# A change to a kernel

A Trainium2 kernel in raw Bass. Each change is traced through the code before it is run; then its result is given, and at the end why.

## The inputs

From the reference program:

~~~python
D_MODEL = 1024
BATCH = 1
SEQ = 512
DEPTH = 1
DEC_BATCH = 1
DEC_SEQ = 32
PAST_LEN = 512
CHUNK = 64
LEFT_CHUNKS = 8
BAND_LEFT = LEFT_CHUNKS * CHUNK
BAND = BAND_LEFT + CHUNK
N_HEADS_A = 8
HEAD_DIM_A = 64
D_ATTN = N_HEADS_A * HEAD_DIM_A
REL_CLIP = 128
N_REL = REL_CLIP + CHUNK
N_HEADS_B = 8
HEAD_DIM_B = 64
D_RWKV = N_HEADS_B * HEAD_DIM_B
DECAY_RANK = 64
ICLR_RANK = 64
GATE_RANK = 128
SHIFT_COLS = 3 * D_RWKV + DECAY_RANK + ICLR_RANK + GATE_RANK
N_BRANCH = 2
PROJ_COLS = 3 * D_ATTN + SHIFT_COLS + N_BRANCH * D_MODEL
D_FF = -(-8 * D_MODEL // (3 * 256)) * 256
RMS_EPS = 1e-6
GN_EPS = 64e-5
NEG_INF = -1e30
kernel_name = 'chunk_hybrid_stream_step'
_drawn_inputs = setup_inputs
def setup_inputs(seed: int = 0) -> dict:
    key = jax.random.key(seed)
    ks = iter(jax.random.split(key, 40))
    nrm = lambda shape, s: jax.random.normal(next(ks), shape, jnp.float32) * s
    W = min(BAND_LEFT, PAST_LEN)
    return {
        'x_prompt': nrm((BATCH, SEQ, D_MODEL), 1.0),
        'x_sample': nrm((DEC_BATCH, DEC_SEQ, D_MODEL), 1.0),
        'cache_attn_k': nrm((DEPTH, DEC_BATCH, W, N_HEADS_A, HEAD_DIM_A), 1.0),
        'cache_attn_v': nrm((DEPTH, DEC_BATCH, W, N_HEADS_A, HEAD_DIM_A), 1.0),
        'state_wkv': nrm((DEPTH, DEC_BATCH, N_HEADS_B, HEAD_DIM_B, HEAD_DIM_B), 0.5),
        'state_shift': nrm((DEPTH, DEC_BATCH, SHIFT_COLS), 1.0),
        'c_prompt': nrm((BATCH, D_MODEL), 1.0),
        'c_sample': nrm((DEC_BATCH, D_MODEL), 1.0),
        'w_ada': nrm((DEPTH, D_MODEL, 6 * D_MODEL), 0.5 * D_MODEL ** -0.5),
        'b_ada': nrm((DEPTH, 6 * D_MODEL), 0.02),
        'g_norm': 1.0 + nrm((DEPTH, 2, D_MODEL), 0.05),
        'w_in': nrm((DEPTH, D_MODEL, PROJ_COLS), D_MODEL ** -0.5),
        'rel_bias': nrm((DEPTH, N_HEADS_A, N_REL), 0.5),
        'mu': jax.random.uniform(next(ks), (DEPTH, SHIFT_COLS), jnp.float32),
        'w0': nrm((DEPTH, D_RWKV), 0.5),
        'w_decay_up': nrm((DEPTH, DECAY_RANK, D_RWKV), 0.5 * DECAY_RANK ** -0.5),
        'a0': nrm((DEPTH, D_RWKV), 0.5),
        'w_iclr_up': nrm((DEPTH, ICLR_RANK, D_RWKV), 0.5 * ICLR_RANK ** -0.5),
        'w_rg_up': nrm((DEPTH, GATE_RANK, D_RWKV), GATE_RANK ** -0.5),
        'k_k': 0.85 + nrm((DEPTH, D_RWKV), 0.1),
        'k_a': 1.0 + nrm((DEPTH, D_RWKV), 0.1),
        'r_k': nrm((DEPTH, N_HEADS_B, HEAD_DIM_B), 0.1),
        'gn_g': 1.0 + nrm((DEPTH, D_RWKV), 0.05),
        'gn_b': nrm((DEPTH, D_RWKV), 0.02),
        'w_out_attn': nrm((DEPTH, D_ATTN, D_MODEL), D_ATTN ** -0.5),
        'w_out_rwkv': nrm((DEPTH, D_RWKV, D_MODEL), D_RWKV ** -0.5),
        'w_out': nrm((DEPTH, D_MODEL, D_MODEL), D_MODEL ** -0.5),
        'w_ffn_in': nrm((DEPTH, D_MODEL, 2 * D_FF), D_MODEL ** -0.5),
        'w_ffn_out': nrm((DEPTH, D_FF, D_MODEL), D_FF ** -0.5),
        'g_final': 1.0 + nrm((D_MODEL,), 0.05),
    }
def setup_inputs(seed=0):
    import zlib
    import numpy as np
    out = dict(_drawn_inputs(seed))
    spreads = {}
    factors = {'cache_attn_k': 5.523,
     'cache_attn_v': 4.749,
     'state_wkv': 2.713,
     'state_shift': 3.541,
     'rel_bias': 5.99,
     'gn_g': 8.0,
     'gn_b': 41.46}
    for name, (base, spread) in spreads.items():
        noise = np.random.default_rng([zlib.crc32(name.encode()), seed]).standard_normal(out[name].shape)
        drawn = base * np.exp(spread * noise) if base else spread * noise
        out[name] = __import__('jax').numpy.asarray(drawn.astype(out[name].dtype))
    for name, factor in factors.items():
        out[name] = (out[name] * factor).astype(out[name].dtype)
    return out
~~~

## The kernel

This version passes the check below. Parts that the changes do not touch are left out, as marked.

~~~python
from contextlib import ExitStack, contextmanager
import concourse.bass as bass
from concourse import mybir
F32 = mybir.dt.float32
F32R = mybir.dt.float32r
ACT = mybir.ActivationFunctionType
ALU = mybir.AluOpType
AX = mybir.AxisListType.X
P = 128
KAPPA = 0.6065306597126334
RMS_EPS, GN_EPS, KK_MIN, NEG = 1e-6, 64e-5, 1e-24, -1e30
class Chain:
# ... lines 13 to 20 left out
        before = self.base + self.n
# ... lines 22 to 26 left out
def build(nc, x_prompt, x_sample, cache_k, cache_v, state_wkv, state_shift, c_prompt, c_sample, w_ada, b_ada,
# ... lines 28 to 31 left out
    T, D = x_prompt.shape[1:]
    TS = x_sample.shape[1]
    L = 64
    PAD = 4
    S0 = T + PAD
    W = S0 + TS
    H = W // 2
    KD = D // P
# ... lines 40 to 44 left out
    FF = w_ffn_out.shape[1]
    FT = FF // P
# ... lines 47 to 53 left out
    UC = 2048
    NSEC = 3
    PERS, HH, HL, XT, RAW, HI, LO, ZS, E = 16512, 20224, 37760, 55296, 72832, 89216, 105600, 121984, 152736
# ... lines 57 to 61 left out
    with ctx:
        def sem(name):
            return ctx.enter_context(nc.semaphore(name))
        at = lambda name, shape, offset, dt=F32: nc.alloc_sbuf_tensor_at(name, shape, dt, offset=offset)
        KS = TT + 1
        WB = 4 * W
# ... lines 68 to 83 left out
        w_raw = at("w_raw", [P, 2, UC], RAW)
        w_hi, w_lo = at("w_hi", [P, 2, UC], HI, F32R), at("w_lo", [P, 2, UC], LO, F32R)
# ... lines 86 to 133 left out
        kcT = at("kcT", [P, T], HH + 15456)
        stv = at("stv", [P, HP, DH], HL + 12288)
        four = [at(n, [P, HP, TS], HL + 13312 + 512 * i) for i, n in enumerate(
# ... lines 137 to 150 left out
        HK, QB = KD // 2, KD // 2 * P
        TSUM, TFF, TOP = E + 26304, ZS + FT * WB, E + 35072
# ... lines 153 to 173 stand in the diff
        def act_hi(c):
            if c < KD:
                return (hh, hl)[c // 4][:, 2 * (c % 4), :]
# ... lines 177 to 179 left out
            return (hh, hl)[(c - 14) // 4][:, 2 * ((c - 14) % 4) + 1, :]
        ps = ctx.enter_context(nc.psum_tensor("ps", [P, 8, 512], F32))
        def pair(q):
# ... lines 183 to 188 stand in the diff
        g_d = nc.dram_tensor("g_d", [2 * KD + HP, P, W], F32, kind="Internal").ap()
        CP, CS_, GN_, BADA = 0, KD, 2 * KD, 4 * KD
        MU = N1
        SSH = MU + ZT
        W0, A0, KKc, KAc, RKc, GG, GB = [SSH + ZT + HP * i for i in range(7)]
        SH1, SCL1, GT1, SH2, SCL2, GT2 = [KD * i for i in range(6)]
# ... lines 195 to 199 left out
        tile_mm, pair_free = sem("tile_mm"), sem("pair_free")
# ... lines 201 to 203 left out
        c_in, c_tr, par_tr, xt_mm, xt_free, xd_mm, xd_free = [sem(n) for n in (
            "c_in", "c_tr", "par_tr", "xt_mm", "xt_free", "xd_mm", "xd_free")]
        diag_done, mod0_ready, h_f32, hh_done, hl_done, sh_ev, x0_in = [sem(n) for n in (
            "diag_done", "mod0_ready", "h_f32", "hh_done", "hl_done", "sh_ev", "x0_in")]
        ada_used, late_used, ada_copied, ada_tr, mod_set, mod_ready = [sem(n) for n in (
            "ada_used", "late_used", "ada_copied", "ada_tr", "mod_set", "mod_ready")]
        sq_done, ss_mm, var_ready, rstd_ready = sem("sq_done"), sem("ss_mm"), sem("var_ready"), sem("rstd_ready")
        hi_done, lo_done, unit_mm = sem("hi_done"), sem("lo_done"), sem("unit_mm")
        spilled, x_back = sem("spilled"), sem("x_back")
        ktok_mm, vtok_mm, ktok_ev, vtok_ev, vtok_out, oah_done = [sem(n) for n in (
# ... lines 214 to 235 left out
        y_mm, y_done, mean_mm, yc_done, ysq, var_mm, var8, rs8, gate_mm, ob_f32, obh_done, ob_done = [
            sem(n) for n in ("y_mm", "y_done", "mean_mm", "yc_done", "ysq", "var_mm", "var8", "rs8", "gate_mm", "ob_f32", "obh_done", "ob_done")]
        mg_f32, mgh_done, mg_done, ah_done, act_done = [sem(n) for n in (
# ... lines 239 to 246 stand in the diff
        g_used, x_last = sem("g_used"), sem("x_last")
        g_in, g_out = ada_in[3:6], ada_in[6:8]
        rg_ev, rg_out, gb_added, wrg_in = c_tr, x_in, par_tr, rb_in
# ... lines 250 to 257 left out
        NWO, NUP, NDN = D // UW, FT, 2 * KD
# ... lines 259 to 262 left out
        U_WO = U_OB + NO
        U_UP = U_WO + NWO
# ... lines 265 to 273 stand in the diff
            return max(0, min(NLATE, -(-NLATE * (u - 1) // 10)))
        T_QKV = 1
# ... lines 276 to 279 left out
        T_UP = T_WO + 2 * NWO
        T_DN = T_UP
        T_Y = T_DN + KD
# ... lines 283 to 286 left out
        TILES = [(t * P, P) for t in range(TT)] + [(S0, TS)]
        BACK = list(range(2 * KD))
        NT, NR_ = HP * TT, 2 * HP
        part = [slice(0, DH), slice(DH, P)]
# ... lines 291 to 312 left out
        def head_at(p, after, late=0):
# ... lines 314 to 362 left out
        def two_by_two(eng, first, n, body):
            end = first + n - n % 2
            if end > first:
                with eng.Fori(0, n // 2) as twice:
                    body(twice * 2 + first, first % 2)
                    body(twice * 2 + (first + 1), (first + 1) % 2)
            if n % 2:
                body(end, end % 2)
        @block.sync
        def _(sp):
# ... lines 373 to 410 left out
            for i in range(3, U_MG):
                sp.wait_ge(lo_done, i - 1)
# ... lines 413 to 419 left out
            def gates_out(u):
                for m in range(2):
                    n = 2 * (u - U_MG) + m
                    sp.wait_ge(pair_free, T_MG + n)
# ... lines 424 to 428 left out
            def wide_columns(w, i, half):
                sp.wait_ge(lo_done, i - 1)
# ... lines 431 to 433 left out
            for i in range(U_MG, U_OA):
                sp.wait_ge(lo_done, i - 1)
# ... lines 436 to 442 left out
            sp.wait_ge(lo_done, U_OA)
# ... lines 444 to 467 left out
            def outw(i):
                sp.wait_ge(lo_done, i - 1)
                columns(w_out, (i - U_WO) * UW, i % 2)
            for n in range(5, len(BACK)):
                gate_back(n)
                if n in (6, 12, 15):
                    outw(U_WO + (6, 12, 15).index(n))
            sp.wait_ge(unit_mm, U_WO)
# ... lines 476 to 479 left out
            def up(i, s):
                sp.wait_ge(lo_done, i - 1)
                for b in range(2):
                    sp.dma_start(slot(s, 0, 8)[:, :, b * P:b * P + P],
                                 w8(w_ffn_in)[:, :, bass.ds(i * P + (b * FF - U_UP * P), P)]).then_inc(raw_in[s], 16)
            def up_blocks(i, s):
                for m, b in enumerate((1, 0)):
# ... lines 487 to 493 stand in the diff
                sp.wait_ge(lo_done, i - 1)
                up_blocks(i, i % 2)
            two_by_two(sp, U_ST + 2, NST - 2, up_later)
            wd = w_ffn_out[0].rearrange("(k p) c -> p k c", p=P)
            dn = lambda s, a, b: w_raw[:, s, 0:KDN * P].rearrange("p (k c) -> p k c", k=KDN)[:, a:b, :]
            def down_load(m, j):
                s = (U_DN + j) % 2
                for a, b in ((0, KDN // 2), (KDN // 2, KDN)):
# ... lines 502 to 508 stand in the diff
                    sp.wait_ge(lo_done, m * 2 + (U_DN - NST + j - 1))
                    down_load(m, j)
            for t, (_, rows) in enumerate(TILES):
# ... lines 512 to 522 left out
        def _(pool):
# ... lines 524 to 532 left out
            def low(i, s, cols=UC):
                pool.wait_ge(hi_done, i + 1)
                if not isinstance(i, int) or i >= 2:
                    pool.wait_ge(unit_mm, i - 1)
                pool.tensor_tensor(w_lo[:, s, 0:cols], w_raw[:, s, 0:cols], w_hi[:, s, 0:cols].bitcast(F32),
                                   ALU.subtract).then_inc(lo_done, 1)
# ... lines 539 to 604 left out
            pool.wait_ge(unit_mm, U_OA)
# ... lines 606 to 647 left out
            pool.wait_ge(hi_done, U_OB + 2)
            pool.tensor_tensor(x_lo[:, :], w_raw[:, (U_OB + 1) % 2, :], x_hi[:, :].bitcast(F32), ALU.subtract)\
                .then_inc(lo_done, 1)
            def token_low(c):
                pool.wait_ge(th_done, TH + c + 1)
                pool.tensor_tensor(tl[:, :, c, :], tq[:, c % 2, :, :], th[:, :, c, :].bitcast(F32), ALU.subtract)\
                    .then_inc(tl_done, 1)
            for i in range(U_WO, U_UP + 1):
                low(i, i % 2)
                if i >= U_WO + 2:
# ... lines 658 to 676 stand in the diff
            rows = lambda ap: ap.rearrange("(t p) -> t p", p=P)
            at = 0
            for v, done in ((c_prompt[0], c_in), (c_sample[0], c_in), (g_norm[0].rearrange("i d -> (i d)"), rows_in),
# ... lines 680 to 690 left out
            for t, (_, rows_) in enumerate(TILES):
# ... lines 692 to 704 left out
            def high(i, s, cols=UC):
                act.wait_ge(raw_in[s], i * 16 + (32 - 16 * s))
                if not isinstance(i, int) or i >= 2:
                    act.wait_ge(unit_mm, i - 1)
                act.activation(w_hi[:, s, 0:cols], w_raw[:, s, 0:cols], ACT.Copy).then_inc(hi_done, 1)
            high(0, 0)
            act.wait_ge(mod0_ready, 1)
            act.wait_ge(xd_free, 2)
            for k in range(KD):
                act.activation(hh[:, k, 0:H], xn[:, k, 0:H], ACT.Copy, scale=gsc[:, 0, k, 0:1]).then_inc(hh_done, 1)
            high(1, 1)
            act.wait_ge(xd_free, 4)
            for k in range(KD):
                act.activation(hh[:, k, H:S0], xn[:, k, H:S0], ACT.Copy, scale=gsc[:, 0, k, 0:1])
                act.activation(hh[:, k, S0:W], xn[:, k, S0:W], ACT.Copy, scale=gsc[:, 0, k, 1:2]).then_inc(hh_done, 1)
# ... lines 720 to 722 left out
            act.activation(hh[:, :, T:T + 2], mod[:, SH1:SH1 + KD, :], ACT.Copy).then_inc(hh_done, 1)
            act.wait_ge(ext_made, 1)
            act.dma_start(ext_d, rbx[:, 0:EXT]).then_inc(ext_out, 16)
            def projected(n, q, dst, done, count, func=ACT.Identity, scale=1.0):
                act.wait_ge(done, count)
                if n >= 2:
                    act.wait_ge(pair_free, n - 1)
                b, c = 2 * q + 1, shc[:, n % 2, :]
                act.activation(c, ps[:, b, T - H:T - H + 2], ACT.Copy, scale=scale).then_inc(sh_ev, 1)
# ... lines 732 to 734 left out
                return act.activation(dst[:, S0:W], ps[:, b, S0 - H:H], func, bias=c[:, 1:2], scale=scale)\
                    .then_inc(pair_free, 1)
# ... lines 737 to 741 left out
            def v_store(t):
                c0, rows_ = TILES[t]
                act.wait_ge(vtok_ev, t + 1)
# ... lines 745 to 886 left out
            def a_attn(u):
# ... lines 888 to 896 left out
                if p == A_PV[2]:
                    act.wait_ge(kct_mm, hp + 1)
                    act.activation(kcT[:, :], ps[:, 7, :], ACT.Copy).then_inc(kct_ev, 1)
                if p == 31:
                    act.wait_ge(o_ev, hp * KS + KS)
                    act.activation(oah[:, hp, :], oaT[:, hp, :], ACT.Copy).then_inc(oah_done, 1)
# ... lines 903 to 949 left out
            act.activation(x_hi[:, :], w_raw[:, s, :], ACT.Copy).then_inc(hi_done, 1)
# ... lines 951 to 955 left out
            for m in range(HP):
                act.wait_ge(ob_f32, m + 1)
                act.activation(obh[:, m, :], sqy[m][:, :], ACT.Copy).then_inc(obh_done, 1)
            for k in range(KD):
                act.wait_ge(mg_f32, k + 1)
                act.activation(mgh[:, k, :], mt1[:, k, :], ACT.Copy).then_inc(mgh_done, 1)
                if k == KD // 2 - 1:
                    high(U_WO, U_WO % 2)
            def tile2(k):
                act.wait_ge(h_f32, k + 1)
                act.activation(hh[:, k, :], tmp_a[:, k % 2, :], ACT.Copy).then_inc(hh_done, 1)
                if k >= 2:
                    act.wait_ge(ss_mm, k - 1)
                act.activation(sq_a[:, k % 2, :], xT[:, k, :], ACT.Square).then_inc(sq_done, 1)
# ... lines 970 to 986 stand in the diff
                    tile2(2 * i - 1)
# ... lines 988 to 1021 stand in the diff
            LAST = NPR * (NST - 1)
            def down_high(i, s):
                act.wait_ge(raw_in[s], i * 16 + (32 - 16 * s))
                if isinstance(i, int) and i < U_DN + 2:
                    act.wait_ge(prod_mm, PROD + LAST + (3, 7)[i - U_DN])
                else:
# ... lines 1028 to 1050 stand in the diff
            for t, (_, rows_) in enumerate(TILES):
                act.wait_ge(yt_mm, t + 1)
                if t:
# ... lines 1054 to 1059 left out
        def _(dve):
# ... lines 1061 to 1066 left out
            dve.memset(ps[:, 5, T - H:S0 - H], 0.0)
            link(dve.memset(xT[:, :, T:S0], 0.0))
            for t, (c0, rows_) in enumerate(TILES):
# ... lines 1070 to 1088 left out
            for h in range(2):
                for k in (0, KD // 2):
                    v = lambda x: x[:, k:k + KD // 2, h * H:(h + 1) * H]
                    tt(v(xn), v(xT), ps[:, 4 + h, 0:H].unsqueeze(1).to_broadcast([P, KD // 2, H]), ALU.mult)\
                        .then_inc(xd_free, 1)
            def norm0():
# ... lines 1095 to 1097 left out
                dve.sem_inc(mod0_ready, 1)
                dve.wait_ge(xd_free, 4)
# ... lines 1100 to 1109 left out
                for k in range(KD):
                    dve.wait_ge(hh_done, KD + k + 1)
                    low_part(k, H, S0, 0)
                    low_part(k, S0, W, 1).then_inc(hl_done, 1)
# ... lines 1114 to 1119 left out
            def half_section(i):
                base = (SCL1, SH1)[i]
                dve.wait_ge(ada_used, 4 * (i + 1))
                dve.tensor_copy(ada_sb[:, :], ps[:, ACC[0], :]).then_inc(ada_copied, 1)
# ... lines 1124 to 1377 left out
            for m in range(HP):
# ... lines 1379 to 1384 left out
                stt(halves(y), pair((m + 1) % 3), -1.0 / DH, halves(y), ALU.mult, ALU.add).then_inc(yc_done, 1)
# ... lines 1386 to 1391 left out
            for m in range(HP + 1):
                if m < HP:
# ... lines 1394 to 1397 left out
                    tt(o[:, :], o[:, :], zs[:, HP + m, 1:W + 1], ALU.add).then_inc(ob_f32, 1)
# ... lines 1399 to 1402 left out
            for i in range(KD):
# ... lines 1404 to 1407 left out
                else:
                    dve.wait_ge(unit_mm, U_OB + i // 4 + 1)
                dve.wait_ge(g_in[n % 3], 16 * (n // 3 + 2))
                tt(halves(g), pair(1 + 2 * (i % 2)), halves(g), ALU.mult).then_inc(pair_free, 1)
                dve.wait_ge(pair_free, T_OB + i)
                tt(mt1[:, i, :], mt1[:, i, :], g, ALU.add).then_inc(mg_f32, 1)
# ... lines 1414 to 1416 left out
                tt(mgl[:, i, :], mt1[:, i, :], mgh[:, i, :].bitcast(F32), ALU.subtract).then_inc(mg_done, 1)
            def residual(q, k, gt):
                g = lambda s: mod[:, bass.ds(k + gt, 1), s:s + 1].rearrange("p a b -> p (a b)")
                xa = xT[:, k, :]
                link(stt(xa[:, 0:H], ps[:, 2 * q, 0:H], g(0), xa[:, 0:H], ALU.mult, ALU.add))
                link(stt(xa[:, H:S0], ps[:, 2 * q + 1, 0:S0 - H], g(0), xa[:, H:S0], ALU.mult, ALU.add))
                return stt(xa[:, S0:W], ps[:, 2 * q + 1, S0 - H:H], g(1), xa[:, S0:W], ALU.mult, ALU.add)
            dve.wait_ge(x_back, 16)
            def token_sums(c):
                if c >= 2:
                    dve.wait_ge(tl_done, TL + c - 1)
                b11, b12, b21, b22 = [tmp_a[:, r, h * H:(h + 1) * H] for r in range(2) for h in range(2)]
                t1, t2, t4, t3 = [tq[:, c % 2, b, :] for b in range(4)]
                tt(t1, b12, b11, ALU.subtract).then_inc(tq_done, 1)
                tt(t3, b12, b22, ALU.subtract).then_inc(tq_done, 1)
                dve.wait_ge(tq_done, TQ + 4 * c + 1)
                tt(t2, b22, t1, ALU.subtract).then_inc(tq_done, 1)
                dve.wait_ge(tq_done, TQ + 4 * c + 3)
                tt(t4, b21, t2, ALU.subtract).then_inc(tq_done, 1)
            for k in range(KD):
# ... lines 1437 to 1439 left out
                else:
                    dve.wait_ge(unit_mm, U_WO + i + 1)
                if k == 0:
                    link(dve.memset(tmp_a[:, :, T + 2:S0], 0.0))
                residual(j, k, GT1).then_inc(pair_free, 1)
                a = tmp_a[:, j, :]
                dve.wait_ge(pair_free, T_WO + k)
                link(sts(a[:, 0:T], xT[:, k, 0:T], gsc[:, 1, k, 0:1], None, ALU.mult))
                link(sts(a[:, S0:W], xT[:, k, S0:W], gsc[:, 1, k, 1:2], None, ALU.mult))
                dve.tensor_copy(a[:, T:T + 2], mod[:, SH2 + k, :]).then_inc(h_f32, 1)
                dve.wait_ge(h_f32, k + 1)
                dve.wait_ge(hh_done, 2 * KD + k + 2)
                tt(hl[:, k, :], a, hh[:, k, :].bitcast(F32), ALU.subtract).then_inc(h2_done, 1)
                if j:
                    token_sums(i)
# ... lines 1455 to 1476 stand in the diff
                dve.wait_ge(ffg, i + (1 - U_UP))
                stt(a[:, 0:T], ff_a[:, 0:T], ff_a[:, T:T + 1], ff_g[:, 0:T], ALU.add, ALU.mult)
                return stt(a[:, S0:W], ff_a[:, S0:W], ff_a[:, T + 1:T + 2], ff_g[:, S0:W], ALU.add, ALU.mult)\
# ... lines 1480 to 1525 stand in the diff
                    residual(j, k2 * 2 + 2 + j, GT2).then_inc(pair_free, 1)
            dve.wait_ge(unit_mm, U_DN - NST + 2 * KD - 2)
            residual(0, KD - 2, GT2).then_inc(pair_free, 1)
            def normed(t):
# ... lines 1530 to 1532 left out
                link(sts(c, c, 1.0 / D, RMS_EPS, ALU.mult, ALU.add))
# ... lines 1534 to 1540 left out
            xa, g = xT[:, KD - 1, :], lambda s: mod[:, GT2 + KD - 1, s:s + 1]
            dve.wait_ge(tile_mm, M_UP + 2)
            stt(xa[:, 0:H], ps[:, 2, 0:H], g(0), xa[:, 0:H], ALU.mult, ALU.add).then_inc(x_last, 1)
            normed(0)
            normed(1)
            dve.wait_ge(unit_mm, U_DN - NST + 2 * KD)
            stt(xa[:, H:S0], ps[:, 3, 0:S0 - H], g(0), xa[:, H:S0], ALU.mult, ALU.add)
            stt(xa[:, S0:W], ps[:, 3, S0 - H:H], g(1), xa[:, S0:W], ALU.mult, ALU.add).then_inc(x_last, 1)
# ... lines 1549 to 1551 left out
        def _(pe):
# ... lines 1553 to 1587 left out
            def ada_flip(sec):
                pe.wait_ge(ada_copied, sec + 2)
# ... lines 1590 to 1592 left out
            def early(n):
                pe.wait_ge(ada_in[n], 16)
                a = n % 4
                if n == 4:
                    pe.wait_ge(ada_copied, 1)
# ... lines 1598 to 1616 left out
            def product(n, q, s, terms, first=True, last=True, ws=None):
                if first and (not isinstance(n, int) or n > 2):
                    pe.wait_ge(pair_free, n - 2)
                hi, lo = ws or (w_hi[:, s, :], w_lo[:, s, :])
                for i, (c, xh, xl) in enumerate(terms):
                    for j, (w, x) in enumerate(((hi, xh), (hi, xl), (lo, xh))):
                        for h in range(2):
                            ins = mm(ps[:, 2 * q + h, 0:H], w[:, c:c + P], x[:, h * H:(h + 1) * H],
                                     first and i == 0 and j == 0, last and i == len(terms) - 1 and j == 2)
                return ins
# ... lines 1627 to 2029 left out
            def first_out():
                pe.wait_ge(lo_done, U_WO + 1)
                for k in range(KD):
                    pe.wait_ge(mg_done, k + 1)
                    for m in range(2):
                        if k == 0:
                            pe.wait_ge(pair_free, T_WO - 2)
# ... lines 2037 to 2040 left out
                        if k == KD - 1:
                            ins.then_inc((tile_mm, unit_mm)[m], 1)
# ... lines 2043 to 2056 left out
            pe.wait_ge(lo_done, U_UP + 1)
            pe.wait_ge(pair_free, T_UP - 1)
            for k in range(KD):
# ... lines 2060 to 2062 left out
                for t, m in enumerate((1, 0)):
                    c = k * UW + m * P
                    for j, (w, x) in enumerate(((w_hi, hh), (w_hi, hl), (w_lo, hh))):
                        for h in range(2):
                            ins = mm(ps[:, 2 * t + h, 0:H], w[:, U_UP % 2, c:c + P],
                                     x[:, k, h * H:(h + 1) * H], k == 0 and j == 0, k == KD - 1 and j == 2)
                    if k == KD - 1:
                        ins.then_inc((tile_mm, unit_mm)[t], 1)
            def seven(i, s):
                odd = lambda h: [[x[:, 2 * c + 1, h * H:(h + 1) * H] for c in range(HK)] for x in (hh, hl)]
# ... lines 2073 to 2091 stand in the diff
            pe.wait_ge(tl_done, TL + HK)
            two_by_two(pe, U_ST, NST, seven)
            def down_terms(part_):
                return [(c * P, act_hi(part_ * KDN + c), al[:, part_ * KDN + c, :]) for c in range(KDN)]
            def down_tile(k, j):
                for part_ in range(2):
# ... lines 2098 to 2111 stand in the diff
            down_tile(KD - 2, 0)
            def turn(t, k0, k1):
                c0, rows_ = TILES[t]
# ... lines 2115 to 2118 left out
            u, n = U_DN - NST + 2 * KD - 2, T_DN + KD - 1
            pe.wait_ge(lo_done, u + 1)
            product(n, 1, 0, down_terms(0), True, False).then_inc(unit_mm, 1)
            pe.wait_ge(lo_done, u + 2)
            for h in range(2):
                for c in range(KDN):
                    hi, lo = act_hi(KDN + c)[:, h * H:(h + 1) * H], al[:, KDN + c, h * H:(h + 1) * H]
                    for j, (w, x) in enumerate(((w_hi, hi), (w_hi, lo), (w_lo, hi))):
                        ins = mm(ps[:, 2 + h, 0:H], w[:, 1, c * P:c * P + P], x, False, c == KDN - 1 and j == 2)
                ins.then_inc((tile_mm, unit_mm)[h], 1)
                if h == 0:
                    pe.wait_ge(pair_free, n - 1)
# ... lines 2131 to 2144 left out
def kernel(**inputs):
# ... lines 2146 to 2154 left out
    T, D = inputs["x_prompt"].shape[1:]
# ... lines 2156 to 2164 left out
~~~

## The check

Each version is built for the chip and then run in the instruction-level simulator with its race detector on. The run must end, and the outputs must be finite and agree with the reference within bounds. A version can fail by a data race, a semaphore race, a deadlock, NaN or inf, wrong values, a read of memory that it has not written, or a refusal by the build. The simulator fills memory that was never written with NaN and refuses most reads of bytes that still belong to an earlier tile.

## Change 1, to the kernel above

~~~diff
--- before.py
+++ after.py
@@ -153,21 +153,16 @@
         a_f, al = at("a_f", [P, FT, W], ZS), at("al", [P, FT, W], ZS, F32R)
         ff_g, ff_a, rest = at("ff_g", [P, W], TFF), at("ff_a", [P, W], TFF + WB + 16), at("rest", [P, 4, H], TFF + 2 * WB + 32)
         tq = at("tq", [P, 2, 4, H], E + 4320)
-        w_sum = at("w_sum", [P, 4, QB], TSUM)
         th, tl = at("th", [P, 4, HK, H], TOP, F32R), at("tl", [P, 4, HK, H], TOP + 4 * HK * 4 * H, F32R)
         ws_hi, ws_lo = at("ws_hi", [P, 7 * QB], HI, F32R), at("ws_lo", [P, 7 * QB], LO, F32R)
         def raw_block(s, m, j):
             return w_raw[:, s, m * KD * P:(m + 1) * KD * P].rearrange("p (c j m) -> p j c m", j=2, m=P)[:, j]
-        def blocks(a, z):
-            return lambda x: x[:, a * QB:z * QB].rearrange("p (c m) -> p c m", m=P)
-        def group_source(s, g):
-            if g == 0:
-                return w_raw[:, s, 0:KD * P].rearrange("p (k m) -> p k m", m=P)
-            if g == 2:
-                return raw_block(s, 1, 1)
-            return w_sum[:, g - 1:g + 1, :].rearrange("p b (c m) -> p (b c) m", m=P)
-        def block_column(p, c):
-            return (2 * c + p) * P if p < 2 else p * QB + c * P
+        def slot_of(x, p):
+            return x[:, p * QB:(p + 1) * QB].rearrange("p (c m) -> p c m", m=P)
+        def block_source(s, p):
+            if p in SUM_BANK:
+                return ps[:, SUM_BANK[p], :].rearrange("p (c m) -> p c m", m=P)
+            return raw_block(s, p // 5, min(p, 1))
         gf_row, rstd2 = at("gf_row", [P, D], 222880), at("rstd2", [P, W], 226976)
         y_sq = at("y_sq", [P, D], TSUM)
         y_sb = [at(f"y_sb{t}", [P, D], TOP + (8768, 12864, 21920, 26016, 30112)[t]) for t in range(KS)]
@@ -183,6 +178,8 @@
             return ps[:, 2 * q:2 * q + 2, 0:H]
         def halves(ap):
             return ap.rearrange("p (h c) -> p h c", h=2)
+        def product_out(s, p):
+            return ps[:, PRODUCT_BANK[p] + (s if p % 2 == 0 else 0), 0:H]
         x_spill = nc.dram_tensor("x_spill", [P, KD, W], F32, kind="Internal").ap()
         ext_d = nc.dram_tensor("ext_d", [NH, EXT], F32, kind="Internal").ap()
         skew_d = nc.dram_tensor("skew_d", [P, NH, EXT], F32, kind="Internal").ap()
@@ -239,8 +236,8 @@
             "mg_f32", "mgh_done", "mg_done", "ah_done", "act_done")]
         h2_done, ffg, act_f32 = [sem(n) for n in ("h2_done", "ffg", "act_f32")]
         tq_done, th_done, tl_done, wsum_done, wshi_done, wslo_done = xt_mm, xd_mm, diag_done, xt_free, ktok_mm, vtok_mm
-        prod_mm, rest_ev, quad_ev, ffg_f32, ffa_f32 = xd_free, ktok_ev, vtok_ev, mod0_ready, ada_copied
-        TQ, TH, TL, WSUM, WSHI, WSLO, PROD, REST, QUAD, FFG, FFA = 5, 1, 5, 5, 5, 5, 4, 5, 5, 1, 4
+        prod_mm, rest_ev, quad_ev, dlo_done, ffa_f32 = xd_free, ktok_ev, vtok_ev, mod0_ready, ada_copied
+        TQ, TH, TL, WSUM, WSHI, WSLO, PROD, REST, QUAD, DLO, FFA = 5, 1, 5, 5, 5, 5, 4, 5, 5, 1, 4
         gf_in, yt_mm, ysq_done, yv, yr, yt_done = [sem(n) for n in (
             "gf_in", "yt_mm", "ysq_done", "yv", "yr", "yt_done")]
         y_out = [sem(f"y_out{q}") for q in range(2)]
@@ -265,9 +262,10 @@
         U_DN = U_UP + NUP
         KDN = FT // 2
         U_ST, NST = U_UP + 1, NUP - 1
-        NPR, NGR = 7, 4
-        FIRST_OF = ((0, 2), (2, 4), (4, 5), (5, 7))
-        GROUP_OF = (0, 0, 1, 1, 2, 3, 3)
+        NPR, NPL, NSM = 7, 3, 4
+        PRODUCT_BANK = (0, 2, 0, 3, 0, 3, 0)
+        SUM_BANK = {2: 4, 3: 5, 4: 6, 6: 7}
+        PLAIN, SUMMED = (0, 1, 5), (2, 3, 4, 6)
         NLATE = (NSEC - 1) * KD
         NFLIP = NSEC + 1
         def late_upto(u):
@@ -487,7 +485,8 @@
                     sp.dma_start(w_raw[:, s, m * KD * P:(m + 1) * KD * P].rearrange("p (k m) -> p k m", k=KD),
                                  w8(w_ffn_in)[:, :, bass.ds(i * P + (b * FF - U_UP * P), P)]).then_inc(raw_in[s], 16)
             def up_later(i, s):
-                sp.wait_ge(wslo_done, i * NGR + (WSLO - (U_ST + 1) * NGR))
+                sp.wait_ge(wsum_done, i * NSM + (WSUM - (U_ST + 1) * NSM))
+                sp.wait_ge(wslo_done, i * NPL + (WSLO - (U_ST + 1) * NPL))
                 up_blocks(i, s)
             up(U_UP, U_UP % 2)
             for i in (U_ST, U_ST + 1):
@@ -502,7 +501,8 @@
                     sp.dma_start(dn(s, a, b), wd[:, j * KDN + a:j * KDN + b, bass.ds(m * P, P)])\
                       .then_inc(raw_in[s], 16)
             for j in range(2):
-                sp.wait_ge(wslo_done, WSLO + NGR * (NST - 1 + j))
+                sp.wait_ge(wsum_done, WSUM + NSM * (NST - 1 + j))
+                sp.wait_ge(wslo_done, WSLO + NPL * (NST - 1 + j))
                 down_load(0, j)
             with sp.Fori(1, KD) as m:
                 for j in range(2):
@@ -658,19 +658,15 @@
                     token_low(i - U_WO - 2)
             token_low(HK - 1)
             def blocks_low(i, s):
-                for g, (a, z) in enumerate(FIRST_OF):
-                    pool.wait_ge(wshi_done, i * NGR + (WSHI + g + 1 - U_ST * NGR))
-                    of = blocks(a, z)
-                    pool.tensor_tensor(of(ws_lo), group_source(s, g), of(ws_hi).bitcast(F32), ALU.subtract)                        .then_inc(wslo_done, 1)
+                for p in PLAIN:
+                    pool.wait_ge(wshi_done, i * NPR + (WSHI + p + 1 - U_ST * NPR))
+                    pool.tensor_tensor(slot_of(ws_lo, p), block_source(s, p), slot_of(ws_hi, p).bitcast(F32), ALU.subtract)                        .then_inc(wslo_done, 1)
             two_by_two(pool, U_ST, NST, blocks_low)
             def down_low(i, s):
                 pool.wait_ge(hi_done, i + (1 - NST))
-                if not isinstance(i, int) or i >= U_DN + 2:
-                    pool.wait_ge(unit_mm, i - (1 + NST))
+                pool.wait_ge(unit_mm, i - (1 + NST))
                 pool.tensor_tensor(w_lo[:, 1 - s, 0:KDN * P], w_raw[:, s, 0:KDN * P],
                                    w_hi[:, 1 - s, 0:KDN * P].bitcast(F32), ALU.subtract).then_inc(lo_done, 1)
-            for i in range(U_DN, U_DN + 2):
-                down_low(i, i % 2)
             two_by_two(pool, U_DN + 2, NDN - 2, down_low)
         @block.scalar
         def _(act):
@@ -970,17 +966,16 @@
             def token_high(c):
                 act.wait_ge(tq_done, TQ + 4 * c + 4)
                 act.activation(th[:, :, c, :], tq[:, c % 2, :, :], ACT.Copy).then_inc(th_done, 1)
-            def blocks_high(i, s, g):
-                a, z = FIRST_OF[g]
-                if g in (0, 2):
+            def block_high(i, s, p):
+                if p in PLAIN:
                     act.wait_ge(raw_in[s], i * 16 + (32 - 16 * s))
                 else:
-                    act.wait_ge(wsum_done, i * 4 + (WSUM + (3, 4)[g // 2] - U_ST * 4))
+                    act.wait_ge(wsum_done, i * NSM + (WSUM + {2: 3, 3: 1, 4: 2, 6: 4}[p] - U_ST * NSM))
                 if isinstance(i, int) and i == U_ST:
-                    act.wait_ge(unit_mm, U_UP + (g >= 2))
+                    act.wait_ge(unit_mm, U_UP + (p >= 4))
                 else:
-                    act.wait_ge(prod_mm, i * NPR + (PROD + z - (U_ST + 1) * NPR))
-                act.activation(blocks(a, z)(ws_hi), group_source(s, g), ACT.Copy).then_inc(wshi_done, 1)
+                    act.wait_ge(prod_mm, i * NPR + (PROD + p + 1 - (U_ST + 1) * NPR))
+                act.activation(slot_of(ws_hi, p), block_source(s, p), ACT.Copy).then_inc(wshi_done, 1)
             for i in range(NWO):
                 high(U_WO + i + 1, (U_WO + i + 1) % 2)
                 if i:
@@ -988,34 +983,38 @@
                     token_high(i - 1)
                 tile2(2 * i)
             tile2(KD - 1)
-            blocks_high(U_ST, U_ST % 2, 0)
             token_high(HK - 1)
+            for p in range(2):
+                block_high(U_ST, U_ST % 2, p)
             act.wait_ge(var_ready, 2)
             act.activation(rstd2[:, :], rstd2[:, :], ACT.Sqrt).then_inc(rstd_ready, 1)
             def gated_silu(i):
-                act.wait_ge(ffg_f32, i + (FFG + 1 - U_UP))
+                act.wait_ge(quad_ev, i * 4 + (QUAD + 12 - U_ST * 4) if not isinstance(i, int) or i > U_UP else QUAD + 4)
                 act.activation(ff_g[:, 0:T], ff_g[:, 0:T], ACT.Silu, bias=ff_g[:, T:T + 1])
                 act.activation(ff_g[:, S0:W], ff_g[:, S0:W], ACT.Silu, bias=ff_g[:, T + 1:T + 2]).then_inc(ffg, 1)
             def kept(i, s, which):
-                p, b = ((0, 0), (2, 2), (3, 0), (4, 3))[which]
+                p = (0, 2, 3, 4)[which]
                 act.wait_ge(prod_mm, i * NPR + (PROD + p + 1 - U_ST * NPR))
-                if which == 1 and not (isinstance(i, int) and i == U_ST):
-                    act.wait_ge(quad_ev, i * 4 + (QUAD + 8 - U_ST * 4))
-                act.activation(rest[:, which, :], ps[:, 4 * (1 - s) + b, 0:H], ACT.Copy).then_inc(rest_ev, 1)
-            blocks_high(U_ST, U_ST % 2, 1)
+                if which < 2:
+                    act.wait_ge(quad_ev, i * 4 + (QUAD + (5, 7)[which] - U_ST * 4))
+                act.activation(rest[:, which, :], product_out(s, p), ACT.Copy).then_inc(rest_ev, 1)
+            for p in range(2, 4):
+                block_high(U_ST, U_ST % 2, p)
             gated_silu(U_UP)
-            for g in (2, 3):
-                blocks_high(U_ST, U_ST % 2, g)
+            for p in range(4, NPR):
+                block_high(U_ST, U_ST % 2, p)
             def up(i, s):
                 kept(i, s, 0)
-                blocks_high(i + 1, 1 - s, 0)
+                block_high(i + 1, 1 - s, 0)
+                block_high(i + 1, 1 - s, 1)
                 kept(i, s, 1)
+                block_high(i + 1, 1 - s, 2)
                 kept(i, s, 2)
-                blocks_high(i + 1, 1 - s, 1)
+                block_high(i + 1, 1 - s, 3)
                 kept(i, s, 3)
-                blocks_high(i + 1, 1 - s, 2)
+                for p in range(4, NPR):
+                    block_high(i + 1, 1 - s, p)
                 gated_silu(i)
-                blocks_high(i + 1, 1 - s, 3)
             up(U_ST, U_ST % 2)
             two_by_two(act, U_ST + 1, NST - 3, up)
             up(U_DN - 2, (U_DN - 2) % 2)
@@ -1028,23 +1027,22 @@
                     act.wait_ge(unit_mm, i - (1 + NST))
                 act.activation(w_hi[:, 1 - s, 0:KDN * P], w_raw[:, s, 0:KDN * P], ACT.Copy).then_inc(hi_done, 1)
             def act_high(c):
-                act.wait_ge(prod_mm, PROD + LAST + (1 if c < KD else 3 if c < 12 else 4 if c < 14 else 6))
+                act.wait_ge(prod_mm, PROD + LAST + (1 if c < KD else 5 if c < 12 else 3 if c < 14 else 7))
                 act.wait_ge(act_f32, c + 1)
                 act.activation(act_hi(c), a_f[:, c, :], ACT.Copy).then_inc(ah_done, 1)
             i, s = U_DN - 1, (U_DN - 1) % 2
             kept(i, s, 0)
-            for c in range(4):
+            for c in range(3):
                 act_high(c)
             kept(i, s, 1)
+            kept(i, s, 2)
             down_high(U_DN, U_DN % 2)
-            kept(i, s, 2)
-            act_high(4)
             kept(i, s, 3)
-            for c in range(5, 8):
+            for c in range(3, 6):
                 act_high(c)
             gated_silu(i)
             down_high(U_DN + 1, (U_DN + 1) % 2)
-            for c in range(8, FT):
+            for c in range(6, FT):
                 act_high(c)
             act.activation(stat[:, 2 * KD - 1:2 * KD], stat[:, 2 * KD - 1:2 * KD], ACT.Sqrt)
             two_by_two(act, U_DN + 2, NDN - 2, down_high)
@@ -1455,22 +1453,26 @@
             dve.wait_ge(ss_mm, KD)
             link(sts(halves(rstd2[:, :]), pair(2), 1.0 / D, RMS_EPS, ALU.mult, ALU.add))
             dve.reciprocal(rstd2[:, :], rstd2[:, :]).then_inc(var_ready, 1)
-            def weight_sums(i, s):
+            def raw_sums(i, s):
                 dve.wait_ge(raw_in[s], i * 16 + (32 - 16 * s))
                 if not (isinstance(i, int) and i == U_ST):
-                    dve.wait_ge(wslo_done, i * NGR + (WSLO - U_ST * NGR))
-                a11, a12, a21, a22 = [raw_block(s, m, j) for m in range(2) for j in range(2)]
-                s1, s2, s4, s3 = [w_sum[:, b, :].rearrange("p (c m) -> p c m", m=P) for b in range(4)]
-                tt(s3, a21, a11, ALU.subtract).then_inc(wsum_done, 1)
-                tt(s1, a21, a22, ALU.add).then_inc(wsum_done, 1)
-                dve.wait_ge(wsum_done, i * 4 + (WSUM + 1 - U_ST * 4))
-                tt(s2, s3, a22, ALU.add).then_inc(wsum_done, 1)
-                dve.wait_ge(wsum_done, i * 4 + (WSUM + 3 - U_ST * 4))
-                tt(s4, a12, s2, ALU.subtract).then_inc(wsum_done, 1)
-            weight_sums(U_ST, U_ST % 2)
+                    dve.wait_ge(dlo_done, i * NSM + (DLO - U_ST * NSM))
+                a11, a21, a22 = raw_block(s, 0, 0), raw_block(s, 1, 0), raw_block(s, 1, 1)
+                tt(block_source(s, 3), a21, a11, ALU.subtract).then_inc(wsum_done, 1)
+                tt(block_source(s, 4), a21, a22, ALU.add).then_inc(wsum_done, 1)
+            def second_sums(i, s):
+                s2, s3 = block_source(s, 2), block_source(s, 3)
+                dve.wait_ge(wsum_done, i * NSM + (WSUM + 1 - U_ST * NSM))
+                tt(s2, s3, raw_block(s, 1, 1), ALU.add).then_inc(wsum_done, 1)
+                dve.wait_ge(wsum_done, i * NSM + (WSUM + 3 - U_ST * NSM))
+                tt(block_source(s, 6), raw_block(s, 0, 1), s2, ALU.subtract).then_inc(wsum_done, 1)
+            def block_low(i, s, p):
+                dve.wait_ge(wshi_done, i * NPR + (WSHI + p + 1 - U_ST * NPR))
+                tt(slot_of(ws_lo, p), block_source(s, p), slot_of(ws_hi, p).bitcast(F32), ALU.subtract).then_inc(dlo_done, 1)
+            raw_sums(U_ST, U_ST % 2)
+            second_sums(U_ST, U_ST % 2)
             dve.wait_ge(rstd_ready, 2)
-            dve.memset(rstd2[:, T:S0], 1.0).then_inc(quad_ev, 4)
-            dve.wait_ge(quad_ev, QUAD + 4)
+            link(dve.memset(rstd2[:, T:S0], 1.0))
             def activated(i):
                 k = i - U_UP
                 a = a_f[:, k, :] if isinstance(k, int) else a_f[:, bass.ds(k, 1), :].rearrange("p a c -> p (a c)")
@@ -1480,46 +1482,78 @@
                     .then_inc(act_f32, 1)
             dve.wait_ge(tl_done, TL + HK)
             link(dve.memset(a_f[:, :, T:S0], 0.0))
+            for p in (2, 3):
+                block_low(U_ST, U_ST % 2, p)
             dve.wait_ge(tile_mm, M_UP + 1)
-            tt(halves(ff_g[:, :]), pair(0), halves(rstd2[:, :]), ALU.mult).then_inc(ffg_f32, 1)
+            tt(halves(ff_g[:, :]), pair(0), halves(rstd2[:, :]), ALU.mult).then_inc(quad_ev, 4)
             dve.wait_ge(unit_mm, U_UP + 1)
             tt(halves(ff_a[:, :]), pair(1), halves(rstd2[:, :]), ALU.mult).then_inc(quad_ev, 4)
+            for p in (4, 6):
+                block_low(U_ST, U_ST % 2, p)
+            raw_sums(U_ST + 1, (U_ST + 1) % 2)
             dve.wait_ge(quad_ev, QUAD + 8)
             activated(U_UP)
-            def quarter(i, s, n):
-                out, p, r, b = ((ff_g[:, 0:H], 1, 0, 1), (ff_g[:, H:W], 5, 2, 2), (ff_a[:, H:W], 6, 1, 0),
-                                (ff_a[:, 0:H], 6, 3, 0))[n]
-                dve.wait_ge(rest_ev, i * 4 + (REST + (1, 3, 2, 4)[n] - U_ST * 4))
+            def quarter(i, s, out, p, of, kept_):
+                dve.wait_ge(rest_ev, i * 4 + (REST + 1 + kept_ - U_ST * 4))
                 dve.wait_ge(prod_mm, i * NPR + (PROD + p + 1 - U_ST * NPR))
-                tt(out, ps[:, 4 * (1 - s) + b, 0:H], rest[:, r, :], ALU.add).then_inc(quad_ev, 1)
-            def gate_up(i, s, between):
+                return tt(out, of, rest[:, kept_, :], ALU.add).then_inc(quad_ev, 1)
+            def gate_first(i, s):
                 dve.wait_ge(act_f32, i - U_UP)
-                quarter(i, s, 0)
-                between()
-                quarter(i, s, 1)
-                dve.wait_ge(quad_ev, i * 4 + (QUAD + 10 - U_ST * 4))
-                tt(ff_g[:, :], ff_g[:, :], rstd2[:, :], ALU.mult).then_inc(ffg_f32, 1)
-                quarter(i, s, 2)
-                quarter(i, s, 3)
-                dve.wait_ge(quad_ev, i * 4 + (QUAD + 12 - U_ST * 4))
+                quarter(i, s, ff_g[:, 0:H], 1, product_out(s, 1), 0)
+                dve.wait_ge(quad_ev, i * 4 + (QUAD + 9 - U_ST * 4))
+                tt(ff_g[:, 0:H], ff_g[:, 0:H], rstd2[:, 0:H], ALU.mult)
+            def up_second(i, s):
+                quarter(i, s, ff_a[:, H:W], 4, rest[:, 2, :], 3)
+            def up_first(i, s):
+                quarter(i, s, ff_a[:, 0:H], 5, product_out(s, 5), 1)
+                dve.wait_ge(quad_ev, i * 4 + (QUAD + 11 - U_ST * 4))
                 tt(ff_a[:, :], ff_a[:, :], rstd2[:, :], ALU.mult).then_inc(ffa_f32, 1)
+            def gate_second(i, s):
+                dve.wait_ge(prod_mm, i * NPR + (PROD + NPR - U_ST * NPR))
+                tt(ff_g[:, H:W], product_out(s, 6), rstd2[:, H:W], ALU.mult).then_inc(quad_ev, 1)
+            def finish_unit(i):
                 dve.wait_ge(ffa_f32, i + (FFA + 1 - U_ST))
                 activated(i)
-            gate_up(U_ST, U_ST % 2, lambda: weight_sums(U_ST + 1, (U_ST + 1) % 2))
-            two_by_two(dve, U_ST + 1, NST - 3, lambda i, s: gate_up(i, s, lambda: weight_sums(i + 1, 1 - s)))
-            gate_up(U_DN - 2, U_DN % 2, lambda: weight_sums(U_DN - 1, (U_DN - 1) % 2))
+            def gate_up(i, s, sums=True):
+                gate_first(i, s)
+                second_sums(i + 1, 1 - s)
+                block_low(i + 1, 1 - s, 2)
+                block_low(i + 1, 1 - s, 3)
+                up_second(i, s)
+                block_low(i + 1, 1 - s, 4)
+                up_first(i, s)
+                gate_second(i, s)
+                block_low(i + 1, 1 - s, 6)
+                if sums:
+                    raw_sums(i + 2, s)
+                finish_unit(i)
+            gate_up(U_ST, U_ST % 2)
+            two_by_two(dve, U_ST + 1, NST - 3, gate_up)
+            gate_up(U_DN - 2, U_DN % 2, False)
             def act_low(c):
                 dve.wait_ge(ah_done, c + 1)
                 tt(al[:, c, :], a_f[:, c, :], act_hi(c).bitcast(F32), ALU.subtract).then_inc(act_done, 1)
-            def first_low():
-                for c in range(6):
-                    act_low(c)
-            gate_up(U_DN - 1, (U_DN - 1) % 2, first_low)
+            def first_down_low(i, s):
+                dve.wait_ge(hi_done, i + 1 - NST)
+                tt(w_lo[:, 1 - s, 0:KDN * P], w_raw[:, s, 0:KDN * P], w_hi[:, 1 - s, 0:KDN * P].bitcast(F32), ALU.subtract)                    .then_inc(lo_done, 1)
+            i, s = U_DN - 1, (U_DN - 1) % 2
+            gate_first(i, s)
+            for c in range(3):
+                act_low(c)
+            first_down_low(U_DN, U_DN % 2)
+            up_second(i, s)
+            act_low(3)
+            up_first(i, s)
+            gate_second(i, s)
+            for c in range(4, 6):
+                act_low(c)
+            finish_unit(i)
+            first_down_low(U_DN + 1, (U_DN + 1) % 2)
             for c in range(6, FT):
                 act_low(c)
             for k in range(2):
                 dve.wait_ge(unit_mm, U_DN - NST + 2 * k + 2)
-                residual(k, k, GT2).then_inc(pair_free, 1)
+                residual(2 + k, k, GT2).then_inc(pair_free, 1)
             with link.loop(KD // 2 - 2, 4) as k2:
                 for j in range(2):
                     dve.wait_ge(unit_mm, k2 * 4 + (U_DN - NST + 4 + 2 * j + 2))
@@ -2073,19 +2107,21 @@
                 made = lambda b: [[x[:, b, c, :] for c in range(HK)] for x in (th, tl)]
                 b11 = [[x[:, 2 * c, 0:H] for c in range(HK)] for x in (hh, hl)]
                 b21, b22, t1, t2, t4, t3 = odd(0), odd(1), made(0), made(1), made(2), made(3)
-                for p, (b, x) in enumerate(((0, b11), (1, b21), (2, t1), (0, t2), (3, t4), (2, b22), (0, t3))):
-                    if p in (0, 2, 4, 5):
-                        pe.wait_ge(wslo_done, i * NGR + (WSLO + GROUP_OF[p] + 1 - U_ST * NGR))
-                    if p == 0:
-                        pe.wait_ge(quad_ev, i * 4 + (QUAD + 4 - U_ST * 4))
-                    fresh = p in (0, 1, 2, 4)
-                    if not fresh:
-                        pe.wait_ge(rest_ev, i * 4 + (REST + {3: 1, 5: 2, 6: 3}[p] - U_ST * 4))
+                for p, x in enumerate((b11, b21, t2, t3, t1, t4, b22)):
+                    if p in PLAIN:
+                        pe.wait_ge(wslo_done, i * NPL + (WSLO + PLAIN.index(p) + 1 - U_ST * NPL))
+                    else:
+                        pe.wait_ge(dlo_done, i * NSM + (DLO + SUMMED.index(p) + 1 - U_ST * NSM))
+                    fresh = p in (0, 1, 3)
+                    if fresh:
+                        pe.wait_ge(quad_ev, i * 4 + (QUAD + {0: 4, 1: 5, 3: 7}[p] - U_ST * 4))
+                    else:
+                        pe.wait_ge(rest_ev, i * 4 + (REST + {2: 1, 4: 2, 5: 3, 6: 4}[p] - U_ST * 4))
                     xh, xl = x
                     for c in range(HK):
-                        w = slice(block_column(p, c), block_column(p, c) + P)
+                        w = slice(p * QB + c * P, p * QB + (c + 1) * P)
                         for j, (wt, xt) in enumerate(((ws_hi, xh), (ws_hi, xl), (ws_lo, xh))):
-                            ins = pe.matmul(ps[:, 4 * (1 - s) + b, 0:H], wt[:, w], xt[c], start=fresh and c == 0 and j == 0,
+                            ins = pe.matmul(product_out(s, p), wt[:, w], xt[c], start=fresh and c == 0 and j == 0,
                                             stop=c == HK - 1 and j == 2, skip_group_check=not fresh)
                     ins.then_inc(prod_mm, 1)
             pe.wait_ge(th_done, TH + HK)
@@ -2098,14 +2134,15 @@
                     i = 2 * k + (U_DN - NST + part_)
                     pe.wait_ge(lo_done, i + 1)
                     product(k + T_DN, j, part_, down_terms(part_), part_ == 0, part_ == 1).then_inc(unit_mm, 1)
-            pe.wait_ge(quad_ev, QUAD + 4 * NST + 4)
+            pe.wait_ge(dlo_done, DLO + NSM * NST)
             for part_ in range(2):
                 pe.wait_ge(lo_done, U_DN - NST + part_ + 1)
                 for c, term in enumerate(down_terms(part_)):
                     pe.wait_ge(act_done, part_ * KDN + c + 1)
-                    ins = product(T_DN, 0, part_, [term], part_ == 0 and c == 0, part_ == 1 and c == KDN - 1)
+                    ins = product(T_DN, 2, part_, [term], part_ == 0 and c == 0, part_ == 1 and c == KDN - 1)
                 ins.then_inc(unit_mm, 1)
-            down_tile(1, 1)
+            down_tile(1, 3)
+            pe.wait_ge(quad_ev, QUAD + 8 + 4 * NST)
             with pe.Fori(1, KD // 2 - 1) as k2:
                 for j in range(2):
                     down_tile(k2 * 2 + j, j)
~~~

### Trace

1. Hunks in diff order.
   - `w_sum`, `blocks`, `group_source` and `block_column` go. `slot_of` and `block_source` come in, and weight sums live in PSUM banks 4 to 7.
   - `product_out`: products use banks 0 to 3.
   - `dlo_done` reuses `mod0_ready` (base 1) in place of `ffg_f32`.
   - Constants: NPR 7, NPL 3, NSM 4.
   - SP waits on `wsum_done` and `wslo_done`.
   - Pool lows only blocks 0, 1, 5. The first two down lows leave Pool.
   - ACT: `block_high`, `kept`, silu wait, tail order.
   - DVE: sums split in two, `block_low`, new quarters, `first_down_low`, `residual(2 + k, ...)`.
   - PE: product order, banks and waits. The first down tiles use pairs 2 and 3.

2. Sizes. T=512, S0=516, W=548, H=274, KD=8, HK=4, QB=512, FT=22, KDN=11, NST=21. A sum is 512 fp32, exactly one 2 KiB bank. `ws_hi` stays 7*512=3584 of 4096 elements.

3. Algebra. Blocks are p0=a11, p1=a12, p2=s2, p3=s3, p4=s1, p5=a22, p6=s4, against b11, b21, t2, t3, t1, t4, b22.
   - `raw_block(s, p // 5, min(p, 1))` gives (0,0), (0,1), (1,1): right.
   - Bank s holds P0, then +s2t2, +s1t1, +s4b22. Bank 3 holds s3t3, then +a22t4.
   - `rest` keeps P0, U2, s3t3 and U2+s1t1.
   - Outputs are P1+P0; rest2+rest3; bank 3+rest1; bank s. All four equal the old quarters.

4. Operands. s2 reads bank 5 and raw SBUF; s4 reads raw SBUF and bank 4; `block_low` reads one bank and `ws_hi`. Each has one PSUM tensor input, as the Trainium skill's PSUM page demands of VectorE. Pool touches only PLAIN blocks, all in SBUF. Outputs to PSUM are fp32.

5. `quad_ev`. The memset's +4 moves to ff_g, and ff_a still gives QUAD+8. Each unit adds 4 in the order ff_g low, up_second, up_first, gate_second.
   - PE at U_ST: p0 waits QUAD+4 (pair 0 evacuated). p1 waits +5 and p3 waits +7, both reached only at +8 (pair 1 evacuated).
   - Middle unit U_ST+5: p0 waits QUAD+24, which is unit U_ST+3's gate_second, the last reader of that parity bank. p1 waits +25, the first inc of unit U_ST+4. p3 waits +27, its third. These are the last readers of banks 2 and 3.
   - `rest`: `kept(0)` waits +5 and `kept(1)` waits +7. The latter also covers rest[2] and rest[3], read by the second inc.

6. Accumulation. p2, p4, p5 and p6 wait `rest_ev` 1, 2, 3 and 4; ACT emits kept 0 to 3 in that order. Each read of a bank finishes before PE adds to it. Starts are p0, p1, p3, so every first write clears its own bank only.

7. Sum lifetime. `raw_sums(i+2)` writes banks 5 and 6 after `dlo_done` counts four lows of unit i+1: for i=U_ST, DLO+8. Each low waits for ACT's `wshi_done`, so both readers are finished. Banks 4 and 7 are rewritten later still on DVE. At the start, pair 2 is read by DVE's rstd2 instruction under `link` before s3 writes bank 5.

8. Is a sum bank read by ACT and DVE together? For bank 5, ACT does p2 before p3, and p2 waits `WSUM+3`, after s2 consumed s3. That closes bank 5. For bank 4, ACT's p2 high waits +3, and DVE's `tt(block_source(s, 6), raw_block(s, 0, 1), s2, ...)` waits the same +3. Nothing orders these two reads. The skill's PSUM page counts two engines reading one bank as a collision on silicon. No bytes are written, so the values carry no data hazard; whether the simulator's detector reports read against read is not shown. This remains open as a risk.

9. Raw refill. SP for U_ST+2 waits WSUM+4 and WSLO+3: all sums and all plain highs and lows of U_ST. The last, U_DN-1, follows the same formula; `down_load(0, j)` waits NST-1+j units.

10. Slot reuse. `block_high(i+1, p)` waits for product p of unit i. For U_ST, slots 0 to 3 are the first 2048 elements and wait U_UP; slots 4 to 6 wait U_UP+1. Down tile 0 writes 1408 elements, within slots 0 to 2, after three products; tile half 1 waits seven.

11. Deadlock walk.
    - Start: ACT highs 0, 1, sqrt, highs 2, 3, silu. DVE recip, sums, memset, lows 2, 3, ff_g, ff_a, lows 4, 6. No cycle: silu needs QUAD+4, which follows lows 2, 3, whose highs precede silu.
    - Steady: among other things, DVE lows 2, 3 of i+1 need products 2, 3 of i; those need lows already done, rest 1 and quad +7 of i-1. `gate_second` needs p6 and rest 4. Low 6 needs ACT high 6, which precedes silu.
    - Last unit: `act_high(0..2)`, kept 1, 2, `down_high(U_DN)`, kept 3 feed DVE's `act_low(0..2)`, down low, `up_second`. No cycle.
    - `finish_unit` follows `act_low(5)`, whose high precedes silu.

12. Loops. DVE runs U_ST+1 for 18 units to U_DN-3, then U_DN-2 with sums off. Sums are thus made through U_DN-1 and no further. ACT matches.

13. `lo_done` now rises from DVE twice, then Pool. Could Pool's increment overtake the second DVE one? Pool waits `unit_mm` for down part 0, which PE ends only after `act_done` 11. `act_low(10)` is queued behind `first_down_low(U_DN+1)` on DVE, a strict FIFO. Ordered.

14. `act_high` thresholds: t1 is now product index 4 (wait 5), t2 index 2 (wait 3), b22 index 6 (wait 7). They match the moved operands. Lines mapping c=8 to 13 are left out; old thresholds imply t1 then t2.

15. Down banks. Tiles 0 and 1 take banks 4 to 7 after `DLO + NSM * NST`; residual reads pairs 2 and 3. Tile 2 returns to bank 0 after QUAD+8+4*21, the last `gate_second`.

16. In-place work. The ff_g low multiply waits +9. It has no increment, but gate_second's later one on the same FIFO covers it before silu. The full ff_a multiply waits +11, and `ffa_f32` guards `activated`.

17. Counts, banks, slots and values agree at start, middle and end. The riskiest new access is the shared read of bank 4 in step 8, where both sides wait at +3; no line orders it, but both are reads of finished data. The riskiest written access, the rewrite of banks 5 and 6, is closed by the `dlo_done` wait in `raw_sums`. The forecast is a pass, with a bank conflict as the main alternative.

Verdict before the run: it passes the check (chance of passing: 66 in 100).

### Result

The version failed with a data race.

~~~text
PsumBankConflict: PSUM bank conflict (core 0): Activation READ(ps) and the earlier DVE READ(ps) both use PSUM bank 4, partitions 0-31, and nothing orders them: the earlier instruction is DVE instruction #796 and engine Activation is only synchronized with DVE instructions through #795.
Prior Instruction I-4117 : DVE TensorTensor wait:S[xt_free]>=8 out=[dt.float32@ps_set+3584:[[4096, 128], [1, 512]]] in=[dt.float32@w_raw_66_set+128:[[4096, 128], [256, 4], [1, 128]], dt.float32@ps_set+2048:[[4096, 128], [1, 512]]] op=AluOpType.subtract  update:S[xt_free]++1
Current Instruction I-2223 : ACT Activation wait:S[unit_mm]>=29 out=[dt.float32r@ws_hi_192_set+1024:[[3584, 128], [1, 512]]] in=[dt.float32@ps_set+2048:[[4096, 128], [1, 512]], 0, 1, 0] func=ActivationFunctionType.Copy  update:S[ktok_mm]++1
~~~

## Trying a fix

Step 8 found this. DVE #796 is s4 = a12 - s2, waiting `xt_free` >= 8 (`WSUM + 3`); I-2223 is block 2's high, released by the same count, so Activation knows only #795. It must wait for s4's own increment, `WSUM + 4`.

~~~diff
--- before.py
+++ after.py
@@ -971,5 +971,5 @@
                     act.wait_ge(raw_in[s], i * 16 + (32 - 16 * s))
                 else:
-                    act.wait_ge(wsum_done, i * NSM + (WSUM + {2: 3, 3: 1, 4: 2, 6: 4}[p] - U_ST * NSM))
+                    act.wait_ge(wsum_done, i * NSM + (WSUM + {2: 4, 3: 1, 4: 2, 6: 4}[p] - U_ST * NSM))
                 if isinstance(i, int) and i == U_ST:
                     act.wait_ge(unit_mm, U_UP + (p >= 4))
~~~

The s4 read of bank 4 now ends before block 2's high in every unit, and `block_low` already waits for that high. Block 3's high follows in ACT order. `second_sums` issues s4 with no wait on that high, so no cycle forms, and all four increments come from DVE in order. The remaining risk is a later fault behind this first-unit stop, most likely in the tail's bank hand-over or in left-out lines. Chance of passing: 86 in 100.

The patched version passed the check.

The run confirms that waiting for s4's increment orders the two reads of bank 4, and no further fault showed, the tail included; the patched version was not run on a chip. It cures the fault and adds no more order than needed. It gives up the overlap of block 2's high with s4's subtraction. No other printed place needs the same mending: block 3's high follows block 2's, and `block_low` waits for each high.

## Why change 1 failed

The rule that decides is on the Trainium skill's PSUM page: two engines on one bank and quadrant collide, ScalarE read with VectorE read included. By that page, an overlap on a chip raises `PSUM_COLLISION`, and colliding readers mostly get wrong data. Before the change s2 lay in `w_sum` in SBUF, where two engines may read the same bytes at once with no bank rule to break.

The trace in hindsight. Step 8 found the exact pair, "Nothing orders these two reads", and then discounted it. Its claim that, with no bytes written, "the values carry no data hazard" is false: the same PSUM page that it cites says that colliding readers mostly receive wrong elements. Step 8 also left open whether the detector reports read against read; the run shows that it does. Step 17 repeated the mistake with "both are reads of finished data" and ranked an unclosed access below a pass.

Step 8's argument for bank 5 holds, since p = 2 waits for s2 before p = 3 reads. The recounts in steps 5, 7 and 13 hold too.

To carry over. When a change moves a shared operand from SBUF to PSUM, list every access to its bank, reads and writes alike, by engine and by 32-partition quadrant. Any two from different engines in one quadrant must be ordered, by a wait of their own or by a chain of waits and queue order. The same semaphore count releasing two readers on different engines gives no order between them.
